# A change to a kernel

A Trainium2 kernel in raw Bass. Each change is traced through the code before it is run; then its result is given, and at the end why.

## The inputs

From the reference program:

~~~python
D_MODEL = 1024
BATCH = 1
SEQ = 1024
DEPTH = 1
HEAD_DIM = 64
N_HEADS = D_MODEL // HEAD_DIM
N_SB_HEADS = N_HEADS // 2
N_DSA_HEADS = N_HEADS - N_SB_HEADS
SB_WIDTH = N_SB_HEADS * HEAD_DIM
DSA_WIDTH = N_DSA_HEADS * HEAD_DIM
MIX_WIDTH = SB_WIDTH + DSA_WIDTH
KV_LORA = D_MODEL // 4
N_IDX_HEADS = 4
IDX_DIM = 64
TOPK_MAX = 256
Q_BLOCK = 128
D_FF = -(-8 * D_MODEL // (3 * 256)) * 256
RMS_EPS = 1e-6
IN_SIZES = (SB_WIDTH, SB_WIDTH, SB_WIDTH,
            DSA_WIDTH, KV_LORA,
            N_IDX_HEADS * IDX_DIM, IDX_DIM,
            N_IDX_HEADS)
IN_COLS = sum(IN_SIZES)
kernel_name = "hybrid_stickbreak_dsa_adaln_block"
_drawn_inputs = setup_inputs
def setup_inputs(seed: int = 0) -> dict:
    key = jax.random.key(seed)
    ks = jax.random.split(key, 20)
    nrm = lambda k, shape, s: jax.random.normal(k, shape, jnp.float32) * s
    gain = lambda k, shape: 1.0 + nrm(k, shape, 0.02)
    L, D = DEPTH, D_MODEL
    return {
        "x": nrm(ks[0], (BATCH, SEQ, D), 1.0),
        "c": nrm(ks[1], (BATCH, D), 1.0),
        "w_mod": nrm(ks[2], (L, D, 6 * D), 0.5 * D ** -0.5),
        "b_mod": nrm(ks[3], (L, 6 * D), 0.02),
        "norm1_gain": gain(ks[4], (L, D)),
        "norm2_gain": gain(ks[5], (L, D)),
        "w_in": nrm(ks[6], (L, D, IN_COLS), D ** -0.5),
        "kv_gain": gain(ks[7], (L, KV_LORA)),
        "w_uk": nrm(ks[8], (L, KV_LORA, HEAD_DIM), KV_LORA ** -0.5),
        "w_uv": nrm(ks[9], (L, KV_LORA, HEAD_DIM), KV_LORA ** -0.5),
        "sb_out_gain": gain(ks[10], (L, SB_WIDTH)),
        "dsa_out_gain": gain(ks[11], (L, DSA_WIDTH)),
        "w_o": nrm(ks[12], (L, MIX_WIDTH, D), MIX_WIDTH ** -0.5),
        "w_gate": nrm(ks[13], (L, D, D_FF), D ** -0.5),
        "w_up": nrm(ks[14], (L, D, D_FF), D ** -0.5),
        "w_down": nrm(ks[15], (L, D_FF, D), D_FF ** -0.5),
        "w_mod_final": nrm(ks[16], (D, 2 * D), 0.5 * D ** -0.5),
        "b_mod_final": nrm(ks[17], (2 * D,), 0.02),
        "final_gain": gain(ks[18], (D,)),
    }
def setup_inputs(seed=0):
    import zlib
    import numpy as np
    out = dict(_drawn_inputs(seed))
    spreads = {}
    factors = {'norm2_gain': 8.0,
     'kv_gain': 8.0,
     'sb_out_gain': 23.408,
     'dsa_out_gain': 24.233,
     'final_gain': 8.796,
     'b_mod_final': 2.94}
    for name, (base, spread) in spreads.items():
        noise = np.random.default_rng([zlib.crc32(name.encode()), seed]).standard_normal(out[name].shape)
        drawn = base * np.exp(spread * noise) if base else spread * noise
        out[name] = __import__('jax').numpy.asarray(drawn.astype(out[name].dtype))
    for name, factor in factors.items():
        out[name] = (out[name] * factor).astype(out[name].dtype)
    return out
~~~

## The kernel

This version passes the check below. Parts that the changes do not touch are left out, as marked.

~~~python
from contextlib import ExitStack
import concourse.bass as bass
from concourse import mybir
F32 = mybir.dt.float32
F32R = mybir.dt.float32r
I32 = mybir.dt.int32
ALU = mybir.AluOpType
ACT = mybir.ActivationFunctionType
AX = mybir.AxisListType
P = 128
SEQ = 1024
D = 1024
NT = SEQ // P
KD = D // P
HD = 64
NH = 8
NPAIR = NH // 2
KV = D // 4
NIH = 4
# ... lines 20 to 24 left out
HALF = SEQ // 2
# ... lines 26 to 35 left out
def soff(i):
    return P * (i * (i + 1) // 2)
class Sems:
    def __init__(self, nc):
        self.nc, self.used = nc, []
    def sem(self, name):
        self.used.append(self.nc.alloc_semaphore(name=name))
        return self.used[-1]
# ... lines 44 to 49 left out
def sbuf(nc, ctx, name, shape, dt=F32):
    return ctx.enter_context(nc.sbuf_tensor(name, shape, dt))
def psum(nc, ctx, name, shape, dt=F32):
    return ctx.enter_context(nc.psum_tensor(name, shape, dt))
# ... lines 54 to 64 left out
def phase0(nc, k, g, A, base, then):
    at = lambda name, shape, kb, dt=F32, more=0: nc.alloc_sbuf_tensor_at(name, shape, dt, offset=base + 1024 * kb + more)
# ... lines 67 to 98 left out
    rs = k.sem("rstd1_ready")
# ... lines 100 to 104 left out
    rows = [(A["b_mod"], R_BMOD, 48), (A["norm1_gain"], R_N1, KD), (A["norm2_gain"], R_N2, KD),
# ... lines 106 to 288 left out
def phase1(nc, k, g, A, scr, before, load_first_head):
    with ExitStack() as ctx:
# ... lines 291 to 297 left out
        rl = sbuf(nc, ctx, "relu", [P, 2, SEQ])
# ... lines 299 to 336 left out
        sqr = k.sem("lat_squared")
# ... lines 338 to 349 left out
        kvt = k.sem("kv_tok_ready")
        vdc = k.sem("vd_copied")
# ... lines 352 to 360 left out
        sl = k.sem("select_chain")
# ... lines 362 to 371 left out
        units = [(i, h) for i in range(2, NT) for h in range(NIH)]
# ... lines 373 to 379 left out
        def weights_high(act, i, n):
            w = width(n)
            act.wait_ge(raw_loaded[n % 2], i * 8 + 16 * (n // 2 + 1))
            if n == T_IKW:
                act.activation(w2h[:, :, 0:w], raw[:, n % 2, :, 0:w], ACT.Copy).then_inc(whi, 1)
# ... lines 385 to 387 left out
            act.activation(wh[:, n % 2, :, 0:w], raw[:, n % 2, :, 0:w], ACT.Copy).then_inc(whi, 1)
# ... lines 389 to 432 left out
        def sync(sp):
# ... lines 434 to 454 left out
            sp.dma_start(wkr[:, :, 0:HD], A["w_uk"][0].rearrange("(t p) n -> p t n", p=P)).then_inc(kvw, 16)
            sp.dma_start(wkr[:, :, HD:P], A["w_uv"][0].rearrange("(t p) n -> p t n", p=P)).then_inc(kvw, 16)
# ... lines 457 to 471 left out
            sp.dma_start(g.kdl[HD:P].bitcast(F32), g.kdl[0:HD].bitcast(F32)).then_inc(kdup, 16)
            for s in range(2):
                sp.wait_ge(spill[s], 16 * NL)
        def scalar(act):
            def evac(i, n, scale):
# ... lines 477 to 480 left out
                act.activation(evf[0:m, n % 2], ps_p[0:m, n % 2], ACT.Copy, scale=scale).then_inc(full, 1)
            def e_hi(i, n, dst=None, again=False):
# ... lines 483 to 486 left out
                act.activation(evh[0:m, n % 2] if dst is None else dst, evf[0:m, n % 2], ACT.Copy).then_inc(hi, 1)
# ... lines 488 to 505 left out
            act.activation(g.wtok[:], ps_s[:, 0, 0:NIH * NT].rearrange("p (a b) -> p a b", b=NIH),
                           ACT.Copy, scale=0.5).then_inc(wtk, 1)
            for u, (i, h) in enumerate(units):
# ... lines 509 to 518 left out
                act.activation(rl[:, u % 2, 0:w], ps_s[:, u % 2, 0:w], ACT.Relu).then_inc(rel, 1)
# ... lines 520 to 532 left out
            for t in range(2):
                act.activation(wks[:, t], wkr[:, t], ACT.Copy, scale=g.cols[:, R_KV + t:R_KV + t + 1]).then_inc(kvs, 1)
            act.wait_ge(kvs, 2)
            act.activation(wkh[:], wks[:], ACT.Copy).then_inc(kvh, 1)
# ... lines 537 to 539 left out
            for t in range(2):
                act.wait_ge(scd, len(units) - 1 + t)
                act.activation(rl[:, t], evf[:, (T_LAT + t) % 2], ACT.Square).then_inc(sqr, 1)
# ... lines 543 to 547 left out
            act.activation(ssv[:], ps_s[:, 0, 0:NT], ACT.Copy, scale=1.0 / KV).then_inc(ssn, 1)
# ... lines 549 to 552 left out
            for i in range(NT):
                act.activation(rl[:, 0, P * i:P * i + P], ps_s[:, 1, P * i:P * i + P], ACT.Copy,
                               scale=g.rkv[:, i:i + 1]).then_inc(kvt, 1)
            act.wait_ge(kvt, NT)
            act.activation(g.vd[:, :, 0:HD], rl[:, 0].rearrange("p (b d) -> p b d", b=NT)[:, :, HD:P],
                           ACT.Copy).then_inc(vdc, 1)
# ... lines 559 to 561 left out
            act.activation(rl[0:HD, 1], ps_s[0:HD, 0], ACT.Copy).then_inc(kfl, 1)
            for top in (0, HD):
                act.activation(g.kdh[top:top + HD], ps_s[0:HD, 0], ACT.Copy).then_inc(kdh, 1)
# ... lines 565 to 578 left out
        def gpsimd(pool):
# ... lines 580 to 597 left out
            for i in range(2):
                s = g.score[:, soff(i):soff(i + 1)]
                pool.tensor_copy(s, g.dist[:, SEQ - P * (i + 1):SEQ]).then_inc(m01, 1)
            for i in range(NT):
# ... lines 602 to 605 left out
                s = g.score[:, soff(i + 1) - P:soff(i + 1)]
                pool.affine_select(out=s, in_=s, compare_op=ALU.is_ge, fill=-BIG if i < 2 else -3e38,
                                   base=0, pattern=[[-1, P]], channel_multiplier=1).then_inc(dgm, 1)
            pool.wait_ge(kvh, 1)
            pool.tensor_tensor(wkl[:], wks[:], wkh[:].bitcast(F32), ALU.subtract).then_inc(kvl, 1)
            weights_low(pool, 0, N1 + 1)
            e_lo(0, T_LAT + 1, dst=latl[:, 1], high=lath[:, 1])
            weights_low(pool, 0, N1 + 2)
            e_lo(0, N1)
            pool.wait_ge(ssn, 1)
# ... lines 616 to 623 stand in the diff
            pool.wait_ge(kdh, 1)
            pool.tensor_tensor(g.kdl[0:HD], rl[0:HD, 1], g.kdh[0:HD].bitcast(F32), ALU.subtract).then_inc(kdl, 1)
            with pool.Fori(2, NL - 2, 2) as i:
                for j in range(2):
                    weights_low(pool, i, N1 + 2 + j)
                    e_lo(i, N1 + j, again=True)
            for j in range(2):
                e_lo(NL - 2, N1 + j, again=True)
        def tensor(pe):
# ... lines 633 to 642 left out
            for i in range(NT):
                last = pe.transpose(ps_s[:, 0, NIH * i:NIH * i + NIH], evf[HD:IKW, 0, P * i:P * i + P],
                                    g.ident[HD:IKW, HD:IKW])
# ... lines 646 to 669 left out
            pe.wait_ge(sqr, 2)
            pe.wait_ge(rel, len(units))
# ... lines 672 to 685 left out
            pe.wait_ge(kvt, NT)
# ... lines 687 to 692 left out
        def vector(dve):
# ... lines 694 to 707 left out
            for u, (i, h) in enumerate(units):
# ... lines 709 to 711 left out
                if h == 0:
                    dve.tensor_scalar(s, rl[:, u % 2, 0:w], g.wtok[:, i, 0:1], None, ALU.mult).then_inc(scd, 1)
                else:
                    dve.wait_ge(scd, u)
                    dve.scalar_tensor_tensor(out=s, in0=rl[:, u % 2, 0:w], scalar=g.wtok[:, i, h:h + 1], in1=s,
                                             op0=ALU.mult, op1=ALU.add).then_inc(scd, 1)
# ... lines 718 to 732 left out
            dve.tensor_scalar(key[:, b], cnt[:, b], float(TOPK), -2.0 ** 31, ALU.is_lt, ALU.mult).then_inc(tk, 1)
# ... lines 734 to 750 left out
            def then(ins):
                ins.then_inc(sl, 1)
                done[0] += 1
                dve.wait_ge(sl, done[0])
# ... lines 755 to 765 left out
            dve.wait_ge(sl, done[0])
# ... lines 767 to 783 left out
        def select_step(dve, i, part, le, eq, cum):
# ... lines 785 to 789 left out
            dve.wait_ge(sl, done[0])
# ... lines 791 to 805 left out
            last.then_inc(sl, 1)
            done[0] += 1
        p = Programs(sync, scalar, gpsimd, tensor, vector)
        p.select_step, p.sl, p.SL_ALL = select_step, sl, SL_PRE + 6 * (NT - 2)
        p.proj, p.full, p.kdh, p.kdup, p.NALL, p.vdc = proj, full, kdh, kdup, N1 + NL, vdc
# ... lines 811 to 813 left out
def upper(gr):
    return 1 - gr % 2
def wide(row):
    return row[1] >= NT // 2
def attention_plan(heads, lead, extra, slots):
    rows = [(h, i) for h in range(heads) for i in reversed(range(NT))]
    nr = len(rows)
    steps = nr + lead + 8
    units, of_step, end = [], [[] for _ in range(steps)], {}
    for r in range(lead, lead + nr):
        gr, q = (r - lead) // 4, (r - lead) % 4
# ... lines 825 to 828 left out
        end[gr] = r
    done_by = [max(n for n, u in enumerate(units) if u[0] == gr) + 1 for gr in range(nr // 4)]
    late = range(slots)
    bank, follows, row_follows, last, used = {}, {}, {}, {}, {}
    for r in range(steps):
        new = r + slots - 1
        if new < nr and wide(rows[new]):
            row_follows[new] = last.pop(("z", new % slots), None)
        free = [("t", 0)] + [("z", x % slots) for x in range(r, r + slots)
                             if (x >= nr and x % slots in late) or (x < nr and not wide(rows[x]))]
        first, behind = extra(r, end)
        events = first + [("u", n) for n in of_step[r]] + behind
        soon = ("z", (new + 1) % slots) if new + 1 < nr and wide(rows[new + 1]) else None
        kept = [b for b in free if b != soon]
        for x, e in enumerate(events):
            among = [soon] if x == 0 and soon in free and len(kept) < len(events) else kept
            bank[e] = min(among, key=lambda b: used.get(b, -1))
            follows[e] = last.get(bank[e])
            last[bank[e]], used[bank[e]] = e, len(bank)
    return rows, units, of_step, end, done_by, bank, follows, row_follows
def attention(nc, k, g, A, scr, p1, base):
    NZ, LEAD, VSTEP = 3, 5, 3
    SBR, SBG, SBP = NH * NT, 2 * NH, NPAIR
    lag = lambda gr: 5 if upper(gr) else 3 if gr < SBG else 2
    def values_at(r):
# ... lines 854 to 860 stand in the diff
    KB = 1024
    at = lambda name, shape, kb, dt=F32, more=0: nc.alloc_sbuf_tensor_at(name, shape, dt, offset=base + KB * kb + more)
    a = [at("a_rows0", [P, 4, SEQ], 0), at("a_rows1", [P, 4, HALF], 16)]
    aT = at("aT", [P, NA, HALF], 24)
    of = at("o_full", [P, 2, HALF], 38)
    sq = at("o_sq", [P, HALF], 42)
    bt = at("beta", [P, NB, SEQ], 44)
    vs = at("sb_v", [P, 2, NT, P], 56)
    qh, ql, ks = ([at(f"{name}{j}", [P, SEQ], 64 + 16 * j + 4 * x, F32R) for j in range(2)]
                  for x, name in enumerate(("sb_q_hi2", "sb_q_lo2", "sb_k_stack")))
    vt = [at(f"sb_vT_{x}", [P, SEQ], 76 + 16 * j, F32R) for j, x in enumerate(("hi", "lo"))]
    pb = at("stick_left", [P, NPB, SEQ + 1], 96)
    zero = at("scan_zero", [P, 1], 104, more=64)
    tied = at("tied", [P, SEQ], 104, more=256)
    summed = at("tied_summed", [P, SEQ], 108, more=256)
    nm, sm, rs = (at(name, [P, SBR], 44, more=256 * x) for x, name in enumerate(("neg_max", "prob_sum", "prob_rsum")))
# ... lines 877 to 883 stand in the diff
        o = psum(nc, ctx, "ps_o", [P, HALF])
    loaded = k.sems("sb_loaded", 2)
    v_loaded = k.sem("sb_v_loaded")
    d_loaded = k.sems("d_loaded", 2)
    wo_loaded = k.sem("wo_loaded")
# ... lines 889 to 891 left out
    zr = k.sem("dz_ready")
# ... lines 893 to 896 left out
    mul = k.sem("a_rows_ready")
    tt = k.sem("neg_logits_ready")
    ex = k.sem("probs_ready")
    td = k.sem("a_transposed")
    cpa = k.sem("aT_copied_by_act")
    cpd = k.sem("aT_copied_by_dve")
    vd = k.sem("o_added")
    od = k.sem("o_stored")
    sqr = k.sem("o_squared")
    sqa = k.sem("o_sq_added")
    ohr = k.sem("oT_hi_ready")
    olr = k.sem("oT_lo_ready")
    wml = k.sems("wmc_loaded", 2)
# ... lines 910 to 917 stand in the diff
    def place(e):
        kind, x = bank[e]
        return z[:, x, HALF:SEQ] if kind == "z" else tr[:]
# ... lines 921 to 935 stand in the diff
        return [gr for gr in range(2 * SBG) if gr in paired(r - (0 if upper(gr) else 2), steps)]
    NMOD, NMODS = KD * (8 - MODB), 10
    def mods_until(r):
        if r <= SBR:
            return NMODS * r // SBR
        return NMODS + (NMOD - NMODS) * min(r - SBR, SBR - 4) // (SBR - 4)
    def mods_at(r):
        return range(mods_until(r), mods_until(r + 1))
    def out_index(gr):
        return 2 * (gr // 4) + gr % 2
    def squares_added(n):
        return (2 * SBP - 2) * (n // (2 * SBP)) + max(0, n % (2 * SBP) - 2)
    def out_parts(gr):
        stage, pair, G = gr // SBG, gr // 4 % SBP, upper(gr)
        x = slice(HALF * G, HALF * G + HALF)
        hi, lo = ((g.osb_hi, g.osb_lo), (g.od_hi, g.od_lo))[stage]
        return stage, pair, G, x, hi, lo
    scr2 = scr.rearrange("t x p n -> (t x p) n")
    def load_head(sp, h):
        j, pair = h % 2, h // 2
        for dst, t0, parts in ((qh, 0, (0, 0)), (ql, 0, (1, 1)), (ks, 4, (0, 1))):
            for x in range(2):
                d = dst[j][HD * x:HD * x + HD]
                row = (2 * (t0 + pair) + parts[x]) * P + HD * j
                sp.dma_start(d.bitcast(F32), scr2[row:row + HD, :]).then_inc(loaded[j], 16)
# ... lines 961 to 964 left out
    def sync(sp):
# ... lines 966 to 973 left out
        sp.wait_ge(p1.proj, p1.NALL)
# ... lines 975 to 986 left out
        for h in range(NH):
# ... lines 988 to 990 left out
            elif h == 1:
                sp.wait_ge(mul, SBR)
            else:
                sp.wait_ge(zr, NT * (h - 1))
            for x in range(2):
                row = (2 * (12 + h // 2) + x) * P + HD * j
                sp.dma_start(qs[j][HD * x:HD * x + HD].bitcast(F32), scr2[row:row + HD, :]).then_inc(d_loaded[j], 16)
            for n in range(mods_by(NH + h - 1), mods_by(NH + h)):
                load_mod(n)
            if h == 0:
                sp.wait_ge(z_rdy, SBR)
# ... lines 1002 to 1007 left out
    def scalar(act):
        act.preload_act_table_set("sigmoid_and_others")
        def betas(r):
            w = P * (rows[r][1] + 1)
            act.wait_ge(z_rdy, r + 1)
            if r >= NB:
                act.wait_ge(mul, r - NB + 1)
            act.activation(bt[:, r % NB, 0:w], z[:, r % NZ, 0:w], ACT.Sigmoid).then_inc(btr, 1)
            act.wait_ge(btr, r + 1)
            act.activation(z[:, r % NZ, 0:w], z[:, r % NZ, 0:w], ACT.Sigmoid, scale=-1.0).then_inc(omr, 1)
        betas(0)
        for r in range(STEPS):
            if r + 1 < SBR:
                betas(r + 1)
            if r == SBR:
                act.preload_act_table_set("exp_and_others")
            if SBR < r <= NR:
                y = r - 1
                w, gr = P * (rows[y][1] + 1), y // 4
                p, c = a[gr % 2][:, rows[y][1] % 4, 0:w], 4 * (gr - SBG) + rows[y][1] % 4
                act.wait_ge(tt, y - SBR + 1)
                act.activation(p, p, ACT.Exp, scale=-1.0, bias=nm[:, y - SBR:y - SBR + 1],
                               accum_out=sm[:, c:c + 1]).then_inc(ex, 1)
            if values_at(r):
                y = r // (2 * NT)
                for x in range(2):
                    act.wait_ge(v_tr, 2 * y + x + 1)
                    if y >= 2:
                        act.wait_ge(vd, done_by[4 * y - 5])
                    act.activation(vs[:, y % 2, 4 * x:4 * x + 4, :],
# ... lines 1038 to 1061 stand in the diff
                n = out_index(gr)
                if gr == LASTG[1]:
                    act.wait_ge(sql, 1)
                elif squares_added(n):
                    act.wait_ge(sqa, squares_added(n))
                act.activation(sq[:] if pair else g.sqsum[:, stage, x], of[:, G], ACT.Square).then_inc(sqr, 1)
    def gpsimd(pool):
# ... lines 1069 to 1073 left out
        def modulate(n):
            c, t = MODB + n // KD, n % KD
            if c == 6 and t == 0:
                pool.wait_ge(p1.sl, p1.SL_ALL)
# ... lines 1078 to 1080 left out
            pool.tensor_tensor(prod[:] if t else g.macc[c], wm[:, n % 2],
                               g.csil[:, t:t + 1].to_broadcast([P, HALF]), ALU.mult).then_inc(mpr, 1)
# ... lines 1083 to 1086 left out
        for r in range(STEPS):
            gr = r // 4
            if r < SBR:
                w = P * (rows[r][1] + 1)
                pool.wait_ge(scd, r + 1)
                if gr >= 2:
                    pool.wait_ge(td, done_by[gr - 2])
                pool.tensor_tensor(a[gr % 2][:, rows[r][1] % 4, 0:w], bt[:, r % NB, 0:w],
                                   pb[:, r % NPB, SEQ - w + 1:SEQ + 1], ALU.mult).then_inc(mul, 1)
            for n in mods_at(r):
                added += modulate(n)
            for gr in paired(r, 2):
                if gr in LASTG:
                    continue
                stage, pair, G, x, hi, lo = out_parts(gr)
                n = out_index(gr)
                pool.wait_ge(ohr, n + 1)
                pool.tensor_tensor(lo[:, pair, x], of[:, G], hi[:, pair, x].bitcast(F32), ALU.subtract).then_inc(olr, 1)
            for gr in squared(r, 2):
                stage, pair, G, x, hi, lo = out_parts(gr)
                n = out_index(gr)
                if pair and gr not in LASTG:
                    pool.wait_ge(sqr, n + 1)
                    pool.tensor_tensor(g.sqsum[:, stage, x], g.sqsum[:, stage, x], sq[:], ALU.add).then_inc(sqa, 1)
    def vector(dve):
        dve.wait_ge(cset, 1 + NPB)
        for r in range(STEPS):
            y, gr = r - SBR, r // 4
            if r < SBR:
                w = P * (rows[r][1] + 1)
                dve.wait_ge(omr, r + 1)
                if r >= NPB:
                    dve.wait_ge(mul, r - NPB + 1)
                dve.tensor_tensor_scan(pb[:, r % NPB, SEQ - w:SEQ][:, ::-1], z[:, r % NZ, 0:w][:, ::-1],
                                       zero[:].to_broadcast([P, w]), 1.0, ALU.mult, ALU.add).then_inc(scd, 1)
                if r % NT >= NT // 2 and r // NT < 3:
                    n = NT // 2 * (r // NT) + r % NT - NT // 2
                    if n == 0:
                        dve.wait_ge(v_loaded, 32)
                    p1.select_step(dve, NSEL + n // 6, n % 6, g.sqsum[:, 1], tied, summed)
            elif r < NR:
                h, i = rows[y]
                w = P * (i + 1)
                if y == 0:
                    dve.wait_ge(mul, SBR)
                    dve.wait_ge(p1.sl, p1.SL_ALL)
                dve.wait_ge(zr, y + 1)
                dve.wait_ge(td, done_by[gr - 2])
                dve.tensor_tensor_reduce(a[gr % 2][:, i % 4, 0:w], z[:, r % NZ, 0:w], g.score[:, soff(i):soff(i + 1)],
# ... lines 1136 to 1148 stand in the diff
                dve.reciprocal(rs[:, 4 * d:4 * d + 4], sm[:, 4 * d:4 * d + 4]).then_inc(rc, 1)
# ... lines 1150 to 1163 stand in the diff
                    dve.wait_ge(ohr, out_index(gr) + 1)
                    dve.tensor_tensor(lo[:, pair, x], of[:, G], hi[:, pair, x].bitcast(F32), ALU.subtract).then_inc(oll, 1)
            for gr in squared(r, 2):
                if gr in LASTG:
                    stage, pair, G, x, hi, lo = out_parts(gr)
                    dve.wait_ge(sqr, out_index(gr) + 1)
                    if gr == LASTG[0]:
                        dve.wait_ge(sqa, squares_added(2 * 2 * SBP - 1) - 1)
                    dve.tensor_tensor(g.sqsum[:, stage, x], g.sqsum[:, stage, x], sq[:], ALU.add).then_inc(sql, 1)
    def tensor(pe):
        def await_freed(e):
            if e is None:
                return
# ... lines 1177 to 1184 stand in the diff
            h, i = rows[r]
            w, j, y, stage = P * (i + 1), h % 2, r - SBR, r // SBR
            if r == NZ - 1:
                pe.wait_ge(p1.full, p1.NALL)
            if i == NT - 1:
                if stage:
                    pe.wait_ge(d_loaded[j], 32 * ((h - NH) // 2 + 1))
                    if y == 0:
                        pe.wait_ge(p1.kdup, 16)
                else:
                    pe.wait_ge(loaded[j], 96 * (h // 2 + 1))
            if r >= NZ:
                if r - NZ < SBR:
                    pe.wait_ge(scd, r - NZ + 1)
                else:
                    pe.wait_ge(tt, y - NZ + 1)
            await_freed(row_follows.get(r))
            block = slice(P * i, P * i + P)
            for c in range(0, w, HALF):
                x = slice(c, min(c + HALF, w))
                if stage:
                    pe.matmul(z[:, r % NZ, x], qs[j][:, block], g.kdh[:, x], start=True, stop=False)
                    last = pe.matmul(z[:, r % NZ, x], qs[j][:, block], g.kdl[:, x], start=False, stop=True)
# ... lines 1208 to 1210 left out
            if stage:
                last.then_inc(zr, 1)
            else:
                pe.matmul(z[:, r % NZ, block], g.tneg[:], g.bigid[:], start=False, stop=True,
                          skip_group_check=True).then_inc(z_rdy, 1)
        pe.wait_ge(p1.kdh, 2)
        for r in range(NZ - 1):
            logits(r)
        def await_place(r, e):
            await_freed(follows[e])
            if r + NZ - 1 < NR and bank[e] == ("z", (r + NZ - 1) % NZ) and r >= 1:
                if r - 1 < SBR:
                    pe.wait_ge(scd, r)
                else:
                    pe.wait_ge(tt, r - SBR)
        for r in range(STEPS):
# ... lines 1227 to 1237 left out
            for n in of_step[r]:
                gr, b = units[n]
                await_place(r, ("u", n))
                if gr < SBG:
                    pe.wait_ge(mul, 4 * gr + 4)
                else:
                    pe.wait_ge(ex, 4 * (gr - SBG) + 4)
                for q in range(left(n) // P, 4):
                    last = pe.transpose(place(("u", n))[:, P * q:P * q + P], a[gr % 2][:, q, P * b:P * b + P], g.ident[:])
                last.then_inc(td, 1)
            if r + NZ - 1 < NR:
                logits(r + NZ - 1)
            for n in of_step[r - 1] if r >= 1 else ():
                gr, b = units[n]
                s = slice(left(n), HALF)
                pe.wait_ge(*copied(n))
                if b == 0:
                    if gr < SBG:
                        pe.wait_ge(v_rdy, 2 * (gr // 4) + 2)
                    elif gr == SBG:
# ... lines 1258 to 1275 stand in the diff
def phase4(nc, ctx, k, g, A, modf, then):
    half = lambda h: slice(HALF * h, HALF * h + HALF)
    NSB, ND4, LEAD = 4, 3, 3
    wh = sbuf(nc, ctx, "wo_hi", [P, KD, D], F32R)
    with ExitStack() as c:
        wl_d = sbuf(nc, c, "wo_lo_d", [P, NPAIR, D], F32R)
# ... lines 1282 to 1286 left out
    rc = sbuf(nc, ctx, "rstd_col", [P, 2 * NT])
# ... lines 1288 to 1352 left out
    def scalar(act):
        for t in range(KD):
# ... lines 1355 to 1357 left out
            act.activation(wh[:, t], w_raw(t), ACT.Copy, scale=g.cols[:, c:c + 1]).then_inc(whr, 1)
# ... lines 1359 to 1364 left out
        for n in range(NY):
# ... lines 1366 to 1368 left out
            act.activation(us[:, n % 2], ps_a[:, n % NSB], ACT.Copy, scale=rc[:, n // 2:n // 2 + 1]).then_inc(ysc, 1)
# ... lines 1370 to 1379 left out
    def gpsimd(pool):
        pool.wait_ge(var, 1)
        pool.tensor_tensor(rc[:, 0:NT], rc[:, 0:NT], g.nhalf[:], ALU.pow)
        pool.tensor_tensor(rc[:, NT:2 * NT], rc[:, NT:2 * NT], g.nhalf[:], ALU.pow).then_inc(rsd, 1)
        pool.wait_ge(s2, 4)
        pool.tensor_scalar(g.rstd2[:, 0:4], g.ss2[:, 0:4], 1.0 / D, EPS, ALU.mult, ALU.add).then_inc(v2, 1)
        pool.wait_ge(v2, 1)
        pool.tensor_tensor(g.rstd2[:, 0:4], g.rstd2[:, 0:4], g.nhalf[:, 0:4], ALU.pow).then_inc(rs2, 1)
        def late_rstd(first, last, count):
            pool.wait_ge(s2, last)
            i = slice(first, last)
            pool.tensor_scalar(g.rstd2[:, i], g.ss2[:, i], 1.0 / D, EPS, ALU.mult, ALU.add).then_inc(v2, 1)
# ... lines 1392 to 1468 left out
    def vector(dve):
        def w_low(t):
            c = (R_SBG if t < NPAIR else R_DG) + t % NPAIR
            dve.wait_ge(whr, t + 1)
            dve.scalar_tensor_tensor(out=w_lo(t), in0=w_raw(t), scalar=g.cols[:, c:c + 1],
                                     in1=wh[:, t].bitcast(F32), op0=ALU.mult, op1=ALU.subtract).then_inc(wlr, 1)
# ... lines 1475 to 1492 left out
        dve.tensor_scalar(rc[:], ps_m[:, 0:2 * NT], 1.0 / (NH * HD), EPS, ALU.mult, ALU.add).then_inc(var, 1)
# ... lines 1494 to 1499 left out
        for n in range(NY):
# ... lines 1501 to 1506 left out
            dve.scalar_tensor_tensor(out=hf[:, n % 2], in0=ps_b[:, n % ND4], scalar=rc[:, NT + i:NT + i + 1],
                                     in1=us[:, n % 2], op0=ALU.mult, op1=ALU.add).then_inc(yfr, 1)
            if n == 1:
# ... lines 1510 to 1513 left out
                dve.scalar_tensor_tensor(out=g.a2[:], in0=mb[:, 8:16], scalar=1.0, in1=g.cols[:, R_N2:R_N2 + 8],
                                         op0=ALU.add, op1=ALU.mult).then_inc(mbs, 1)
# ... lines 1516 to 1518 left out
            dve.tensor_tensor(yg[:, n % 2], hf[:, n % 2], g1[:, half(c)], ALU.mult).then_inc(ygr, 1)
# ... lines 1520 to 1531 left out
NPOS = 7
# ... lines 1533 to 1538 left out
        self.at = {job: q for q, job in enumerate(self.order)}
    def through(self, m, x, kinds):
        return sum(self.order[q][1] in kinds for q in range(self.at[m, x] + 1))
# ... lines 1542 to 1545 left out
def phase5(nc, k, g, A, out, modf, p4, then):
# ... lines 1547 to 1578 left out
    sl = [low(f"wgu_lo{x}", [P, 4, P], wslot(x) + 2, F32R) for x in range(NPOS)]
    sf = [low(f"wgu_sum{x}", [P, 4, P], wslot(x) + 2) for x in range(NPOS)]
    raw = [high(f"wgu_raw{x}", [P, KD, 2 * P], 104 - 8 * x) for x in range(2)]
    u2, p1 = (high(name, [P, 2, HALF], kb) for name, kb in (("u2_part", 56), ("p1_part", 52)))
# ... lines 1583 to 1587 left out
    def place(x):
        if x in (4, 10, 11):
            return base + 1024 * {4: 16, 10: 32, 11: 40}[x]
        return top - 1024 * (16 if x == 5 else 48 - 8 * x if x < 4 else 88 - 8 * (x - 6))
# ... lines 1592 to 1656 left out
    add = k.sem("down_added")
# ... lines 1658 to 1667 left out
    od = k.sem("out_ready")
# ... lines 1669 to 2063 left out
    def vector(dve):
# ... lines 2065 to 2093 left out
        def w_lo(m, x):
            dve.wait_ge(whi, J.at[m, x] + 1)
            if x in SUMS:
                dve.wait_ge(sums, sums_through(m, {P_S1: P_S2, P_S2: P_S4}.get(x, x)))
            s = slot(m, x)
            src = sf[s][:] if x in SUMS else part(m, x)
            dve.tensor_tensor(sl[s][:], src, sh[s][:].bitcast(F32), ALU.subtract).then_inc(wld, 1)
        def u2_of(m):
            dve.wait_ge(done, J.at[m, P_S2] + 1)
            dve.wait_ge(p1r, m + 1)
            dve.tensor_tensor(u2[:, m % 2], bank(m, Y), p1[:, m % 2], ALU.add).then_inc(u2r, 1)
# ... lines 2105 to 2107 left out
        def finish(m, c):
# ... lines 2109 to 2114 left out
            if m % 2:
# ... lines 2116 to 2118 left out
                dve.tensor_tensor(dst, dst, sg[:, c], ALU.mult).then_inc(mulr, 1)
        def first_act(n):
# ... lines 2121 to 2128 left out
            dve.tensor_tensor(acts[:, S_A11], bank(m, X), sg[:, 0], ALU.mult).then_inc(mulr, 1)
        def act_sums(n):
            dve.wait_ge(mulr, 4 * n + 3)
            dve.tensor_tensor(acts[:, S_S1], acts[:, S_A21], acts[:, S_A22], ALU.add).then_inc(asm, 1)
            dve.tensor_tensor(acts[:, S_S3], acts[:, S_A11], acts[:, S_A21], ALU.subtract).then_inc(asm, 1)
            dve.wait_ge(asm, 4 * n + 2)
            dve.tensor_tensor(acts[:, S_S2], acts[:, S_S1], acts[:, S_A11], ALU.subtract).then_inc(asm, 1)
        def last_act_sum(n):
            dve.wait_ge(mulr, 4 * n + 4)
            dve.wait_ge(asm, 4 * n + 3)
            dve.tensor_tensor(acts[:, S_S4], acts[:, S_A12], acts[:, S_S2], ALU.subtract).then_inc(asm, 1)
        def d_lo(q):
            dve.wait_ge(dhi, q + 1)
            dve.tensor_tensor(bl[q % NSLOT][:, 0], braw[entry(q)][:, 0], bh[q % NSLOT][:, 0].bitcast(F32),
                              ALU.subtract).then_inc(dla, 1)
# ... lines 2144 to 2228 left out
        def final_vectors():
# ... lines 2230 to 2234 left out
            dve.scalar_tensor_tensor(out=afin, in0=afin, scalar=1.0, in1=fg[:], op0=ALU.add, op1=ALU.mult).then_inc(abr, 1)
        def gated(e, y, i, c):
# ... lines 2237 to 2239 left out
            dve.tensor_tensor(t, ps[:, y], g.g2[:, half(c)], ALU.mult).then_inc(gtd, 1)
            dve.wait_ge(gtd, e + 1)
            dve.tensor_tensor(g.x1[:, i, half(c)], g.x1[:, i, half(c)], t, ALU.add).then_inc(add, 1)
        def add_gated(n, u, b, i, c):
# ... lines 2244 to 2248 left out
            dve.tensor_tensor(t, u[:, b], g.g2[:, half(c)], ALU.mult).then_inc(u2g, 1)
            dve.wait_ge(u2g, n + 1)
            dve.tensor_tensor(g.x1[:, i, half(c)], g.x1[:, i, half(c)], t, ALU.add).then_inc(x1u, 1)
        def gained(i):
            dve.wait_ge(add, 9 + i)
            if i >= 2:
                dve.wait_ge(od, i - 1)
            dve.tensor_tensor(xw[:, i % 2], g.x1[:, i], afin, ALU.mult).then_inc(xwr, 1)
        def final(i):
            dve.wait_ge(rfr, i + 1)
            dve.wait_ge(xwr, i + 1)
            dve.scalar_tensor_tensor(out=g.x1[:, i], in0=xw[:, i % 2], scalar=rf[:, i:i + 1], in1=bfin,
                                     op0=ALU.mult, op1=ALU.add).then_inc(od, 1)
# ... lines 2262 to 2322 left out
def emit(nc, A, out):
    with ExitStack() as ctx:
        k = Sems(nc)
        scr = nc.dram_tensor("scr_qkv", [16, 2, P, SEQ], F32, kind="Internal").ap()
        modf = nc.dram_tensor("scr_mod_final", [P, 2 * D], F32, kind="Internal").ap()
        g = Names()
        g.ident = sbuf(nc, ctx, "ident", [P, P])
# ... lines 2330 to 2337 left out
        with ExitStack() as co:
# ... lines 2339 to 2343 left out
            with ExitStack() as c03:
                g.bigid = sbuf(nc, c03, "big_ident", [P, P], F32R)
                g.tneg = sbuf(nc, c03, "tneg", [P, P], F32R)
                g.identr = sbuf(nc, c03, "ident_rounded", [P, P], F32R)
                g.qscale = sbuf(nc, c03, "qscale", [P, 16])
                g.nslope = sbuf(nc, c03, "nslope", [P, NH])
                g.a1 = sbuf(nc, c03, "a1", [P, KD])
                g.b1 = sbuf(nc, c03, "b1", [P, KD])
                g.wtok = sbuf(nc, c03, "wtok", [P, NT, NIH])
                g.rkv = sbuf(nc, c03, "rkv", [P, NT])
                g.score_offset = nc.sbuf_base
# ... lines 2355 to 2361 stand in the diff
                base = nc.sbuf_base
                with ExitStack() as c01:
                    g.hTh = sbuf(nc, c01, "hTh", [P, KD, SEQ], F32R)
                    g.hTl = sbuf(nc, c01, "hTl", [P, KD, SEQ], F32R)
                    g.dist = c01.enter_context(nc.sbuf_tensor("dist", [P, SEQ], F32, side="right"))
                    g.tneg_f = c01.enter_context(nc.sbuf_tensor("tneg_f", [P, P], F32, side="right"))
                    then = Names()
                    p0 = phase0(nc, k, g, A, base, then)
                    p1 = phase1(nc, k, g, A, scr, p0, lambda sp: pa.load_head(sp, 0))
                    then.first_loads, then.first_highs = p1.first_loads, p1.first_highs
                    then.first_lows, then.first_products, then.third_high = p1.first_lows, p1.first_products, p1.third_high
# ... lines 2373 to 2459 left out
~~~

## The check

Each version is built for the chip and then run in the instruction-level simulator with its race detector on. The run must end, and the outputs must be finite and agree with the reference within bounds. A version can fail by a data race, a semaphore race, a deadlock, NaN or inf, wrong values, a read of memory that it has not written, or a refusal by the build. The simulator fills memory that was never written with NaN and refuses most reads of bytes that still belong to an earlier tile.

## Change 1, to the kernel above

~~~diff
--- before.py
+++ after.py
@@ -616,8 +616,9 @@
             pool.tensor_scalar(ssv[:], ssv[:], 1.0, EPS, ALU.mult, ALU.add).then_inc(ssn, 1)
             pool.wait_ge(ssn, 2)
             pool.tensor_tensor(g.rkv[:], ssv[:], g.nhalf[:], ALU.pow).then_inc(rkv, 1)
-            pool.wait_ge(kvt, NT)
-            pool.tensor_copy(g.vd[:, :, HD:P], rl[:, 0].rearrange("p (b d) -> p b d", b=NT)[:, :, HD:P]).then_inc(vdc, 1)
+            pool.wait_ge(vdc, 1)
+            pool.tensor_tensor(g.vd[:, :, HD:P], rl[:, 0].rearrange("p (b d) -> p b d", b=NT)[:, :, HD:P],
+                               g.vd[:, :, 0:HD].bitcast(F32), ALU.subtract).then_inc(vdc, 1)
             weights_low(pool, 0, N1 + 3)
             e_lo(0, N1 + 1)
             pool.wait_ge(kfl, 1)
@@ -854,7 +855,7 @@
         return r < SBR and r % (2 * NT) == VSTEP
     def extra(r, end):
         v = [("v", 2 * (r // (2 * NT)) + x) for x in range(2)] if values_at(r) else []
-        return v, [("s", gr) for gr in range(SBG, 2 * SBG) if end.get(gr, -99) == r]
+        return v, [("o", gr) for gr in range(SBG, 2 * SBG) if gr % 4 >= 2 and end.get(gr, -99) + 2 == r]
     rows, units, of_step, end, done_by, bank, follows, row_follows = attention_plan(2 * NH, LEAD, extra, NZ)
     NR, STEPS = len(rows), len(of_step)
     NB, NPB, NA = 3, 2, 4
@@ -877,7 +878,9 @@
     qs = [at("d_q_stack0", [P, SEQ], 64, F32R), at("d_q_stack1", [P, SEQ], 45, F32R)]
     wm = at("wmod_c", [P, 2, HALF], 32)
     prod = at("mod_prod_c", [P, HALF], 36)
-    spr = at("rsum_spread", [P, 2, HALF], 51)
+    aTh = at("aT_hi", [P, NA, HALF], 24, F32R)
+    aTl = at("aT_lo", [P, NA, HALF], 49, F32R)
+    ot = at("o_tokens", [P, 2, 4, 2, HD], 57)
     with ExitStack() as ctx:
         z = psum(nc, ctx, "ps_z", [P, NZ, SEQ])
         tr = psum(nc, ctx, "ps_at", [P, HALF])
@@ -910,8 +913,10 @@
     mpr = k.sem("modc_product")
     mad = k.sem("modc_added")
     rc = k.sem("d_rsum_ready")
-    sd = k.sem("rsum_spread_done")
-    sc = k.sem("rsum_spread_copied")
+    oad = k.sem("d_o_parts_added")
+    otn = k.sem("d_o_normalised")
+    ott = k.sem("d_o_transposed")
+    ofc = k.sem("d_o_copied")
     oll = k.sem("oT_lo_last_ready")
     sql = k.sem("o_sq_last_added")
     LASTG = (2 * SBG - 2, 2 * SBG - 1)
@@ -921,15 +926,23 @@
     def by_act(n):
         gr, b = units[n]
         return b % 2 == (0 if upper(gr) or gr < SBG else 1)
+    def sparse(n):
+        return units[n][0] >= SBG
+    def act_copies(n):
+        return sum(sparse(m) or by_act(m) for m in range(n + 1))
+    def dve_copies(n):
+        return sum(sparse(m) or not by_act(m) for m in range(n + 1))
     def copied(n):
-        return cpa if by_act(n) else cpd, sum(by_act(m) == by_act(n) for m in range(n + 1))
+        return (cpa, act_copies(n)) if by_act(n) and not sparse(n) else (cpd, dve_copies(n))
+    def pairs_done(gr):
+        return 2 * ((gr - SBG) // 4) + gr % 2
     def left(n):
         gr, b = units[n]
         return P * max(0, b - 4 * upper(gr))
     def ended(r, steps):
         return [gr for gr in end if end[gr] + steps == r]
-    def spread(r):
-        return [gr for gr in end if gr >= SBG and end[gr] == r]
+    def turned(r):
+        return [gr for gr in end if gr >= SBG and gr % 4 >= 2 and end[gr] + 2 == r]
     def paired(r, steps):
         return [gr for gr in end if gr % 4 >= 2 and end[gr] + lag(gr) + steps == r]
     def squared(r, steps):
@@ -1038,24 +1051,26 @@
                                    place(("v", 2 * y + x)).rearrange("p (b d) -> p b d", b=4),
                                    ACT.Copy).then_inc(v_rdy, 1)
             for n in of_step[r]:
-                if not by_act(n):
+                if not by_act(n) and not sparse(n):
                     continue
                 s = slice(left(n), HALF)
                 act.wait_ge(td, n + 1)
                 if n >= NA:
                     act.wait_ge(vd, n - NA + 1)
-                act.activation(aT[:, n % NA, s], place(("u", n))[:, s], ACT.Copy).then_inc(cpa, 1)
-            for gr in spread(r):
-                d = gr - SBG
-                lanes = slice(HD * (gr // 2 % 2), HD * (gr // 2 % 2) + HD)
-                act.wait_ge(sd, d + 1)
-                if d >= 4:
-                    act.wait_ge(od, gr - 3)
-                act.activation(spr[lanes, upper(gr)], place(("s", gr))[lanes], ACT.Copy).then_inc(sc, 1)
+                act.activation((aTh if sparse(n) else aT)[:, n % NA, s], place(("u", n))[:, s], ACT.Copy).then_inc(cpa, 1)
+            for gr in turned(r):
+                act.wait_ge(ott, pairs_done(gr) + 1)
+                act.wait_ge(olr, out_index(gr) - 1)
+                if out_index(gr) >= 2:
+                    act.wait_ge(sqr, out_index(gr) - 1)
+                act.activation(of[:, upper(gr)], place(("o", gr)), ACT.Copy).then_inc(ofc, 1)
             for gr in paired(r, 1):
                 stage, pair, G, x, hi, lo = out_parts(gr)
                 n = out_index(gr)
-                act.wait_ge(od, gr + 1)
+                if stage:
+                    act.wait_ge(ofc, pairs_done(gr) + 1)
+                else:
+                    act.wait_ge(od, gr + 1)
                 act.activation(hi[:, pair, x], of[:, G], ACT.Copy).then_inc(ohr, 1)
             for gr in squared(r, 1):
                 stage, pair, G, x, hi, lo = out_parts(gr)
@@ -1136,13 +1151,18 @@
                                          g.nslope[:, h:h + 1], 3e38, ALU.add, ALU.min,
                                          nm[:, y:y + 1]).then_inc(tt, 1)
             for n in of_step[r]:
-                if by_act(n):
+                if by_act(n) and not sparse(n):
                     continue
                 s = slice(left(n), HALF)
-                dve.wait_ge(td, n + 1)
                 if n >= NA:
                     dve.wait_ge(vd, n - NA + 1)
-                dve.tensor_copy(aT[:, n % NA, s], place(("u", n))[:, s]).then_inc(cpd, 1)
+                if sparse(n):
+                    dve.wait_ge(cpa, act_copies(n))
+                    dve.tensor_tensor(aTl[:, n % NA, s], place(("u", n))[:, s], aTh[:, n % NA, s].bitcast(F32),
+                                      ALU.subtract).then_inc(cpd, 1)
+                else:
+                    dve.wait_ge(td, n + 1)
+                    dve.tensor_copy(aT[:, n % NA, s], place(("u", n))[:, s]).then_inc(cpd, 1)
             if y >= 5 and r % 4 == 1 and y // 4 <= SBG:
                 d = y // 4 - 1
                 dve.wait_ge(ex, 4 * d + 4)
@@ -1150,14 +1170,24 @@
             for gr in ended(r, 1):
                 lanes, G = slice(HD * (gr // 2 % 2), HD * (gr // 2 % 2) + HD), upper(gr)
                 dve.wait_ge(vd, done_by[gr])
-                if gr >= 4:
-                    dve.wait_ge(olr, out_index(gr) - 1)
-                    dve.wait_ge(sqr, out_index(gr) - 1)
                 if gr < SBG:
+                    if gr >= 4:
+                        dve.wait_ge(olr, out_index(gr) - 1)
+                        dve.wait_ge(sqr, out_index(gr) - 1)
                     dve.tensor_copy(of[lanes, G], o[lanes]).then_inc(od, 1)
                 else:
-                    dve.wait_ge(sc, gr - SBG + 1)
-                    dve.tensor_tensor(of[lanes, G], o[lanes], spr[lanes, G], ALU.mult).then_inc(od, 1)
+                    d = gr - SBG
+                    parts = o[:].rearrange("p (q x d) -> p q x d", q=4, x=2)
+                    mine = ot[:, G, :, gr // 2 % 2]
+                    if d >= 4:
+                        dve.wait_ge(ott, pairs_done(gr - 4) + 1)
+                    dve.tensor_copy(mine, parts[:, :, 0]).then_inc(oad, 1)
+                    dve.wait_ge(oad, d + 1)
+                    dve.tensor_tensor(mine, parts[:, :, 1], mine, ALU.add).then_inc(od, 1)
+                    dve.wait_ge(od, gr + 1)
+                    dve.wait_ge(rc, d + 1)
+                    dve.tensor_tensor(mine, mine, rs[:, 4 * d:4 * d + 4].unsqueeze(2).to_broadcast([P, 4, HD]),
+                                      ALU.mult).then_inc(otn, 1)
             for gr in paired(r, 2):
                 if gr in LASTG:
                     stage, pair, G, x, hi, lo = out_parts(gr)
@@ -1177,8 +1207,8 @@
             kind, n = e
             if kind == "v":
                 pe.wait_ge(v_rdy, n + 1)
-            elif kind == "s":
-                pe.wait_ge(sc, n - SBG + 1)
+            elif kind == "o":
+                pe.wait_ge(ofc, pairs_done(n) + 1)
             else:
                 pe.wait_ge(*copied(n))
         def logits(r):
@@ -1258,18 +1288,24 @@
                         pe.wait_ge(p1.vdc, 2)
                     if gr >= 1:
                         pe.wait_ge(od, gr)
-                v = vs[:, gr // 4 % 2, b] if gr < SBG else g.vd[:, b]
-                pe.matmul(o[:, s], v, aT[:, n % NA, s], start=(b == 0), stop=(b == 4 * upper(gr) + 3),
-                          skip_group_check=True).then_inc(vd, 1)
-            for gr in spread(r):
-                d = gr - SBG
-                await_freed(follows["s", gr])
-                pe.wait_ge(rc, d + 1)
-                for b in range(4):
-                    last = pe.matmul(place(("s", gr))[:, P * b:P * b + P],
-                                     rs[:, 4 * d + b:4 * d + b + 1].to_broadcast([P, P]), g.ident[:],
-                                     start=True, stop=True)
-                last.then_inc(sd, 1)
+                if gr < SBG:
+                    pe.matmul(o[:, s], vs[:, gr // 4 % 2, b], aT[:, n % NA, s], start=(b == 0),
+                              stop=(b == 4 * upper(gr) + 3), skip_group_check=True).then_inc(vd, 1)
+                else:
+                    for q in range(left(n) // P, 4):
+                        x = slice(P * q, P * q + P)
+                        pe.matmul(o[:, x], aTh[:, n % NA, x], g.vd[:, b], start=(b == 0 and q == 0), stop=True,
+                                  skip_group_check=True)
+                        last = pe.matmul(o[:, P * q:P * q + HD], aTl[:, n % NA, x], g.vd[:, b, 0:HD], start=False,
+                                         stop=True, skip_group_check=True)
+                    last.then_inc(vd, 1)
+            for gr in turned(r):
+                await_freed(follows["o", gr])
+                pe.wait_ge(otn, gr - SBG + 1)
+                for q in range(4):
+                    last = pe.transpose(place(("o", gr))[:, P * q:P * q + P],
+                                        ot[:, upper(gr), q].rearrange("p h d -> p (h d)"), g.ident[:])
+                last.then_inc(ott, 1)
     p = Programs(sync, scalar, gpsimd, tensor, vector)
     p.load_head = load_head
     return p
@@ -2355,7 +2391,7 @@
                 g.score = sbuf(nc, c03, "score", [P, soff(NT)])
                 g.kdh = sbuf(nc, c03, "kdh", [P, SEQ], F32R)
                 g.kdl = sbuf(nc, c03, "kdl", [P, SEQ], F32R)
-                g.vd = sbuf(nc, c03, "vd", [P, NT, P])
+                g.vd = sbuf(nc, c03, "vd", [P, NT, P], F32R)
                 g.cnt = sbuf(nc, c03, "cnt", [P, 8])
                 g.need = sbuf(nc, c03, "need", [P, 8])
                 g.thr = sbuf(nc, c03, "thr", [P, 8], I32)
~~~

### Trace

1. The diff, hunk by hunk.
 - Phase 1 Pool: the lower half of `g.vd` becomes `rl - g.vd hi`, behind `vdc >= 1`.
 - `extra`: event `("s", gr)` at `end` becomes `("o", gr)` at `end + 2`, for `gr % 4 >= 2` only.
 - Memory: `spr` (51-55 KiB) goes; `aTh` 24-32, `aTl` 49-57 and `ot` 57-61 come in.
 - Semaphores: `sd`, `sc` out; `oad`, `otn`, `ott`, `ofc` in.
 - Helpers: `sparse`, `act_copies`, `dve_copies`, `copied`, `pairs_done`, `turned`.
 - ACT: copies every sparse unit to `aTh`; evacuates "o" into `of`.
 - DVE: subtracts to `aTl`; adds, normalises into `ot`.
 - PE: per-`q` products into `o`, then transposes of `ot`.
 - `g.vd` becomes F32R, same size.

2. `g.vd` in phase 1. ACT waits `kvt >= NT`, writes `g.vd[:, :, 0:HD]` and raises `vdc` to 1. Pool waits `vdc >= 1`, reads `rl[:, 0]` and the hi half, writes the lo half, raises `vdc` to 2. Can the wait at 1 be met by another increment? Only Pool's own later one exists besides, so no. Dropping the `kvt` wait is covered because ACT passed it before its increment. PE still does `pe.wait_ge(p1.vdc, 2)` at `gr == SBG`. Pool writing F32R through a subtract has the form already used for `g.kdl`.

3. New addresses, in KiB from base. `aTl` is 4*512*4 B = 8 KiB, 49-57; `qs[1]` is 45-49, so they touch end to start. `rs` ends at 44.75. `ot` is 2*4*2*64*4 B = 4 KiB, 57-61. Old holders are `bt` 44-56 and `vs` 56-64. The first `aTl` write is unit 96 (8 pairs of 8+4 units over stage 0), step at least SBR + LEAD = 69. DVE has by then run `dve.wait_ge(mul, SBR)` at `y == 0`, so all Pool reads of `bt` are done. The piece 56-57 is `vs` slot 0, blocks 0 and 1, last read for gr 8..11; `vd >= n - 3` is far past that. `ot` spans both `vs` slots, but its first write follows `vd >= done_by[16]`, after every stage 0 product. What lines 1002-1007 load, and where, is not printed.

4. `aTh` aliases `aT`. For n = 96 ACT waits `td >= 97` and `vd >= 93`, so the product of unit 92, last reader of slot 0, is complete. Later, n = 100 waits `vd >= 97`; that product waited for `cpd`, hence also for DVE's read of `aTh`. The same `vd` wait guards `aTl`.

5. Counts. In stage 0 `cpa` counts the `by_act` units and `cpd` the others; from 96 on both rise once per unit. `copied(n)` for sparse n is `(cpd, dve_copies(n))`, and DVE waits `cpa >= act_copies(n)` before reading the place. Is the removed `td` wait missed? ACT's increment followed `td >= n + 1`, so it is implied. ACT and DVE thus read the PSUM bank one after the other, and PE reuses it only after `cpd`.

6. Products into `o`. `aTh[:, n % NA, x]` is keys by queries and `g.vd[:, b]` keys by 128, giving queries by (hi, lo). All operands are F32R. At b = 0, `left` is 0, so q = 0 comes first with `start`. The Trainium skill's PSUM page says this clears the bits of the whole 2 KiB bank on the written quadrants: q = 1..3 then overwrite, and the `aTl` product accumulates on 64 columns already set. Only one group is open in `o`, because of `pe.wait_ge(od, gr)`. Could `od` rise before both reads of `o` finish? The copy raises `oad`, DVE waits `oad >= d + 1`, and the add, the second reader, raises `od`. The unit order (b = 0 first) lies in omitted lines; the old `start=(b == 0)` depended on it too, though that is not evidence by itself for anything beyond order.

7. Arithmetic. `parts` is (q, x, d); `mine` is [P, 4, 64]. Only one input of the add is PSUM. `sm` column `c` is 4*d + i % 4, so `rs[:, 4*d:4*d+4]` lines up with q, one value per query partition. The reciprocal for d is issued at r = 69 + 4d, while `ended` is at least 70 + 4d, so `rc >= d + 1` cannot block the queue against itself. The transposed (h d) rows match the old lanes HD*(gr // 2 % 2). The omitted lo*lo term is second order.

8. `ot` reuse. gr 20 (d = 4) waits `ott >= pairs_done(16) + 1` = 1, raised by the transposes of gr 18, which read that G. gr 21 waits 2, from gr 19. gr 31 waits `pairs_done(27) + 1` = 6: turned 18, 19, 22, 23, 26, 27. That is right.

9. `of` and the removed DVE waits. ACT for gr 18 (index 8) waits `olr >= 7` and `sqr >= 7`, so index 6, same G, is subtracted and squared. gr 31 (index 15) waits 14; `olr` reaches 14 because only LASTG (14, 15) is skipped. hi then waits `ofc >= pairs_done(gr) + 1`, issued by ACT earlier, at `end + 2` against at least `end + 3`.

10. Place of "o". `turned` uses only `await_freed`, not `await_place`. Could the bank hold row r - 1 unread? `logits(r + 2)`, earlier on PE in that step, waits `tt >= r - SBR`, which covers it. For r >= 126 there is no such call, but row 125 onward has i <= 2 and never uses the upper half. The next user, unit or wide row, waits `ofc`.

11. Deadlock. PE step `end + 2` needs `otn` from DVE step `end + 1`, which needs the last products, in PE step `end + 1`. ACT's "o" copy at `end + 2` needs PE's transposes, last in that step; the next PE waiter on `ofc` is in a later step. If all events share `tr`, each waits on a copy in the same step that ACT and DVE can reach. No cycle appears.

12. Weighing. Two more semaphores net stay under a limit whose present use is not printed. The riskiest access is DVE's `aTl` over the old `bt` and `vs`, closed by `dve.wait_ge(mul, SBR)` and the `vd` wait. No fault was found; the forecast is that the version should pass.

Verdict before the run: it passes the check (chance of passing: 83 in 100).

### Result

The version deadlocked.

~~~text
DeadlockException: Deadlock detected!
simulate(): machine quiescent with 8 timeline(s) still parked — deadlock:
  Core 0: DVE waits for PE, PE waits for DVE.
  The program has branches, so an instruction said to be still to come may never run.
  Core 0: DVE is stuck at I-7141 (CustomDveAnt, kernel.py:1150): a_transposed (Sem191) is 103 and must be >= 104. PE I-4571 (Matmult, kernel.py:1276) would add 1, but comes 1 instruction after I-4570, where PE is stuck; 88 more instructions would add to it.
  Core 0: PE is stuck at I-4570 (EventSemaphore, just before kernel.py:1276): aT_copied_by_dve (Sem193) is 54 and must be >= 55. DVE I-7144 (TensorTensor, kernel.py:1161) would add 1, but comes 3 instructions after I-7141, where DVE is stuck; 89 more instructions would add to it.
  Core 0: ACT is stuck at I-1416 (EventSemaphore, just before kernel.py:1060): a_transposed (Sem191) is 103 and must be >= 104. PE I-4571 (Matmult, kernel.py:1276) would add 1, but comes 1 instruction after I-4570, where PE is stuck; 88 more instructions would add to it.
  Core 0: SP is stuck at I-339 (DMACopy, kernel.py:984): modc_product (Sem202) is 16 and must be >= 17. PL I-2348 (TensorTensor, kernel.py:1096) would add 1, but comes 2 instructions after I-2345, where PL is stuck; 31 more instructions would add to it.
  Core 0: PL is stuck at I-2345 (TensorTensor, kernel.py:1119): oT_hi_ready (Sem198) is 7 and must be >= 8. ACT I-1419 (Activation, kernel.py:1074) would add 1, but comes 2 instructions af
~~~

## Trying a fix

DVE is parked at `tensor_tensor_reduce` for `td >= 104`; PE, before the transpose that brings 104, needs `cpd >= 55`. Upper group 16 has units 96 to 103, so `done_by[16]` is 104: DVE is at r = 72, gr 18. Stage 0 leaves `cpd` at 48, so 55 is unit 102's copy, whose place unit 103 reuses. Units 102 and 103 likely share step 72 (lines 825-828 are left out). DVE issues that copy only after the blocked reduce. Previously `by_act(102)` left it to ACT; the sparse `copied` and the two-engine copy set this off. ACT, SP and Pool waits follow; the message is cut in Pool's. Stage 1 copies must precede the reduce on DVE. Weakening its `td` wait would expose `a` to overwriting. Every even group recurs through the same loop.

~~~diff
--- before.py
+++ after.py
@@ -1140,15 +1140,4 @@
                         dve.wait_ge(v_loaded, 32)
                     p1.select_step(dve, NSEL + n // 6, n % 6, g.sqsum[:, 1], tied, summed)
-            elif r < NR:
-                h, i = rows[y]
-                w = P * (i + 1)
-                if y == 0:
-                    dve.wait_ge(mul, SBR)
-                    dve.wait_ge(p1.sl, p1.SL_ALL)
-                dve.wait_ge(zr, y + 1)
-                dve.wait_ge(td, done_by[gr - 2])
-                dve.tensor_tensor_reduce(a[gr % 2][:, i % 4, 0:w], z[:, r % NZ, 0:w], g.score[:, soff(i):soff(i + 1)],
-                                         g.nslope[:, h:h + 1], 3e38, ALU.add, ALU.min,
-                                         nm[:, y:y + 1]).then_inc(tt, 1)
             for n in of_step[r]:
                 if by_act(n) and not sparse(n):
@@ -1164,4 +1153,15 @@
                     dve.wait_ge(td, n + 1)
                     dve.tensor_copy(aT[:, n % NA, s], place(("u", n))[:, s]).then_inc(cpd, 1)
+            if SBR <= r < NR:
+                h, i = rows[y]
+                w = P * (i + 1)
+                if y == 0:
+                    dve.wait_ge(mul, SBR)
+                    dve.wait_ge(p1.sl, p1.SL_ALL)
+                dve.wait_ge(zr, y + 1)
+                dve.wait_ge(td, done_by[gr - 2])
+                dve.tensor_tensor_reduce(a[gr % 2][:, i % 4, 0:w], z[:, r % NZ, 0:w], g.score[:, soff(i):soff(i + 1)],
+                                         g.nslope[:, h:h + 1], 3e38, ALU.add, ALU.min,
+                                         nm[:, y:y + 1]).then_inc(tt, 1)
             if y >= 5 and r % 4 == 1 and y // 4 <= SBG:
                 d = y // 4 - 1
~~~

DVE now releases unit 102's place before it waits for unit 103's transpose. The copies need only ACT's copies, the step's transposes and older products; PE's row waits reach back to row r - 1, reduced in the previous DVE step. Stage 0 keeps its order of scan, then copies, and no count changes. The remaining risk is what the deadlock hid: the first writes to `ot`, the per-query products, and the left-out loads near the new addresses. Chance of passing: 82 in 100.

The patched version passed the check.

The pass confirms that the cycle is gone and that the new buffers stand; it was not run on a chip. The patch cures the fault and keeps the change. "Stage 1 copies must precede the reduce" is too broad: the cycle takes two units of one step in one bank, so only rows 72, 80 and so on to 120 need it if a lower group has one unit a step (lines 825-828 are left out). The other reductions now also stand behind copies. "Every even group recurs" is false: the even groups 16 to 28 do, but no row reduction waits for group 30. That units 102 and 103 share step 72 was inferred; the message fits it, since it puts the copy of unit 102 three instructions after the blocked reduce of that step.

## Why change 1 failed

The rule comes from the code and the message: a wait cannot stand ahead of the increment that it depends on in one queue. Rows 72 to 74 are wide, so `free` holds only `("t", 0)` and consecutive units share `tr`. Before the change, a release by ACT stood outside DVE's queue. A chip would hang too (not run), since the Trainium skill calls VectorE's queue strict FIFO.

The trace in hindsight. Step 11 went wrong: "each waits on a copy in the same step that ACT and DVE can reach." DVE's reach was assumed; the instructions ahead of the copy in DVE's step were not listed. `dve.wait_ge(td, done_by[gr - 2])` is printed before `for n in of_step[r]`, and `end[16]` = 72 = 4 * 18 makes that wait ask for the last unit transposed in the same step.

Step 5 came close. It noted that "PE reuses it only after `cpd`", but did not ask what that new dependence on DVE meets in DVE's own order. Step 12 then ranked a memory overlap as the main risk; the patched version passes with that overlap unchanged. The recounted numbers of steps 7, 8 and 10 hold.

To carry over. When a change makes the release of a shared buffer depend on another engine, list every wait ahead of that release in that engine's own queue, and check whether one of them needs, directly or through another engine, the next user of the buffer.
